# A change to a kernel

A Trainium2 kernel in raw Bass. Each change is traced through the code before it is run; then its result is given, and at the end why.

## The inputs

From the reference program:

~~~python
D_MODEL = 1024
BATCH = 1
SEQ = 256
DEPTH = 2
DEC_BATCH = 8
DEC_SEQ = 4
PAST_LEN = 2048
PAGE_SIZE = 128
GLA_HEADS = 4
GLA_DK = D_MODEL // 2
GLA_DV = D_MODEL
GLA_HDK = GLA_DK // GLA_HEADS
GLA_HDV = GLA_DV // GLA_HEADS
GLA_GATE_RANK = 16
GLA_TAU = 16.0
GLA_CHUNK = 64
GLA_SPLITS = [GLA_DK, 2 * GLA_DK, 2 * GLA_DK + GLA_DV, 2 * GLA_DK + 2 * GLA_DV]
GLA_IN = 2 * GLA_DK + 2 * GLA_DV + GLA_GATE_RANK
D_RNN = 1280
RG_BLOCKS = 8
RG_BLOCK = D_RNN // RG_BLOCKS
CONV_W = 4
RG_C = 8.0
PEER_HEADS = 8
PEER_NKEYS = 128
PEER_N = PEER_NKEYS * PEER_NKEYS
PEER_DQ = 256
PEER_DHALF = PEER_DQ // 2
PEER_TOPK = 16
PEER_TOKEN_BLOCK = 256
EPS = 1e-6
N_GLA = (DEPTH + 1) // 2
N_RG = DEPTH // 2
kernel_name = 'hybrid_gla_rglru_peer_step'
~~~

The reference program's inputs, by name, type and shape:

~~~text
x_prompt: float32 [1, 256, 1024]
x_sample: float32 [8, 4, 1024]
c_prompt: float32 [1, 1024]
c_sample: float32 [8, 1024]
state_gla: float32 [1, 8, 4, 128, 256]
state_rglru_h: float32 [1, 8, 1280]
state_rglru_conv: float32 [1, 8, 3, 1280]
ada_w: float32 [2, 1024, 6144]
ada_b: float32 [2, 6144]
norm_mix_g: float32 [2, 1024]
norm_ffn_g: float32 [2, 1024]
gla_w_in: float32 [1, 1024, 3088]
gla_w_gate2: float32 [1, 16, 512]
gla_b_gate: float32 [1, 512]
gla_onorm_g: float32 [1, 256]
gla_w_out: float32 [1, 1024, 1024]
rg_w_in: float32 [1, 1024, 2560]
rg_conv_w: float32 [1, 4, 1280]
rg_conv_b: float32 [1, 1280]
rg_w_a: float32 [1, 8, 160, 160]
rg_b_a: float32 [1, 1280]
rg_w_x: float32 [1, 8, 160, 160]
rg_b_x: float32 [1, 1280]
rg_lambda: float32 [1, 1280]
rg_w_out: float32 [1, 1280, 1024]
peer_w_q: float32 [2, 1024, 2048]
peer_sub_keys: float32 [2, 8, 2, 128, 128]
peer_u: float32 [2, 16384, 1024]
peer_v: float32 [2, 16384, 1024]
final_norm_g: float32 [1024]
~~~

## The kernel

This version passes the check below. Parts that the changes do not touch are left out, as marked.

~~~python
from contextlib import ExitStack
import concourse.bass as bass
from concourse import mybir
F32 = mybir.dt.float32
F32R = mybir.dt.float32r
U32 = mybir.dt.uint32
BF16 = mybir.dt.bfloat16
ALU = mybir.AluOpType
ACT = mybir.ActivationFunctionType
AX_X = mybir.AxisListType.X
P = 128
D = 1024
KD = D // P
SEQ = 256
NB, NT = 8, 4
T = SEQ + NB * NT
NSEQ = 1 + NB
EPS = 1e-6
HEADS, HDV = 4, 256
CH = 64
NCH = SEQ // CH
TAU = 16.0
RANK = 16
DR = 1280
RT = DR // P
PH, TOPK, NKEY = 8, 16, 128
SLOTS = PH * TOPK
GROUPS = SEQ // 2
LATE = GROUPS // 2
EARLY = NKEY - LATE
POOL_LOWS = 56
PICKS = PH // 4 * TOPK
GRING = 3
GUSES = [len(range(b, 2 * PICKS, GRING)) for b in range(GRING)]
def spread(first, step):
    at = {}
# ... lines 37 to 43 left out
RING = 4
PAR_COLS = {}
_at = 0
for _name, _n in (("ada_b", 96), ("mix_g", 16), ("ffn_g", 16), ("final_g", 8), ("b_gate", 4), ("onorm_g", 2),
                  ("lam", RT), ("b_a", RT), ("b_x", RT), ("conv_w", 4 * RT), ("conv_b", RT)):
# ... lines 49 to 53 left out
for _name, _n in (("ident", 128), ("iota", 128), ("keep", T), ("causal", CH), ("sample_causal", 32), ("seq_mask", NB)):
    CON_COLS[_name] = (_at, _at + _n)
    _at += _n
CON_N = _at
# ... lines 58 to 65 stand in the diff
ADA_FIRST = 5
U0_ITEMS = []
for _c in range(NKEY):
# ... lines 69 to 76 left out
MIX_ITEMS = []
# ... lines 78 to 83 stand in the diff
U_LOADS = (len(U0_ITEMS), NKEY)
STREAM, SPLIT, LOWS, BANKED, RAW = {}, {}, {}, {}, {}
# ... lines 86 to 95 stand in the diff
    return at % RING, (STREAM[f"uv{lay}"] // RING + at // RING + 1) * 16
# ... lines 97 to 102 stand in the diff
def ada_job(c):
    for n, b in enumerate(ADA_BODIES):
# ... lines 105 to 107 left out
def build_step(nc, xt, ct, par, con, ada, gla_in, w_lr, w_gate2, gla_out, wq, keys, u_tab, u_rows, v_tab, rg_in, gates,
               rg_out, rg_tail, gla_state, h_state, conv_state,
               y_out, gla_p_out, gla_s_out, h_out, conv_p_out, conv_s_out):
    with ExitStack() as ctx:
        def sb(name, shape, dt=F32):
            return ctx.enter_context(nc.sbuf_tensor(name, shape, dt))
        def sem(name):
            return ctx.enter_context(nc.semaphore(name))
        hid_hi = sb("hid_hi", [P, KD, T], F32R)
        hid_lo = sb("hid_lo", [P, KD, T], F32R)
        raw = sb("raw", [P, RING, D])
# ... lines 119 to 123 left out
        sel_i = sb("sel_i", [P, 2, T])
# ... lines 125 to 133 left out
        def area(at, *dims, dt=F32, parts=P):
            n = 1
            for d in dims:
                n *= d
            v = arena[0:parts, at:at + n]
            if dt != F32:
                v = v.bitcast(dt)
            if len(dims) == 2:
                return v.rearrange("p (a b) -> p a b", a=dims[0])
            if len(dims) == 3:
                return v.rearrange("p (a b c) -> p a b c", a=dims[0], b=dims[1])
            return v
# ... lines 146 to 182 left out
        xb = area(0, RT, T)
        yb = area(2880, RT, T)
        xc = area(5760, RT, T)
        g_r = area(8640, RT, T)
        g_i = area(11520, RT, T)
        av = area(14400, RT, T)
        mult = xb
        xs = area(17280, RT, NB, 7)
        h0 = area(17840, RT, NB)
        conv0 = area(17920, RT, NB, 3)
# ... lines 193 to 198 stand in the diff
        mix_r = area(8640, KD, T)
# ... lines 200 to 208 left out
        slot = area(19328, 3, SLOTS)
# ... lines 210 to 218 left out
        oh_b = w_lo[:, 0, 0:512].rearrange("p (g t n) -> p g t n", g=2, t=2)
# ... lines 220 to 223 left out
        def pcol(name, a=0, b=None):
            lo, hi = PAR_COLS[name]
            return parm[:, lo + a:hi if b is None else lo + b]
# ... lines 227 to 230 left out
        pu = ctx.enter_context(nc.psum_tensor("pu", [P, 4, 512], F32))
        pm = ctx.enter_context(nc.psum_tensor("pm", [P, 4, 512], F32))
        raw_full = [sem(f"raw_full{s}") for s in range(RING)]
# ... lines 234 to 239 left out
        lo_done = sem("lo_done")
        split_used = sem("split_used")
        raw_used = sem("raw_used")
        gate_used = sem("gate_used")
        pu_evac = sem("pu_evac")
# ... lines 245 to 250 left out
        smp_low = sem("smp_low")
# ... lines 252 to 279 left out
        (lr_ready, lrt_ready, z_ready, absz_ready, minz_ready, log_ready, cum_ready, exps_ready, dend_ready,
         edend_ready, ke_ready, q_ready, qk_ready, tr_ready, tr_evac, sc_ready, sc_masked, qm_zero, qm_ready,
         kem_ready, os_ready, os_evac, o_ready, o_evac, ds_ready, s_new, st_in, st_used, stn_ready, st_out,
         omean_ready, oroot_ready, oinv_ready, osc_ready, otr_ready, og_ready, og_low, gla_p_done) = [sem(n) for n in (
            "lr_ready", "lrt_ready", "z_ready", "absz_ready", "minz_ready", "log_ready", "cum_ready", "exps_ready",
            "dend_ready", "edend_ready", "ke_ready", "q_ready", "qk_ready", "tr_ready", "tr_evac", "sc_ready",
# ... lines 286 to 303 stand in the diff
        TR_AFTER = {4: 1, 5: 2, 6: 3, 7: 4, 8: 6, 9: 5, 10: 9, 11: 10, 12: 11, 13: 13}
        O_BANK = [3, 2, 3, 2]
        OG_ORDER = [0, 2, 1, 3, 4, 5, 6, 7]
# ... lines 307 to 320 stand in the diff
        def mix_src(at):
            kind, c = MIX_ITEMS[at]
            return ada[c] if kind == "ada" else gla_in[c]
        def mix_freed(eng, at):
            kind, c = MIX_ITEMS[at]
            if kind == "ada":
# ... lines 327 to 332 stand in the diff
            for n in range(KD):
                sp_.dma_start(first_w[:, 2 * n:2 * n + 2, :], ada[2 * n:2 * n + 2].rearrange("c p d -> p c d")).then_inc(
                    first_in[n], 16)
            for n, name in enumerate(order):
                total = counts[name]
# ... lines 338 to 347 stand in the diff
                if name[:2] == "wq":
                    sp_.wait_ge(x_ready, KD + 2 * KD * int(name[2]))
                    sp_.dma_start(x_keep, x).then_inc(x_out, 16)
                if name == "gla_in":
# ... lines 352 to 361 stand in the diff
                        for at in range(RING, len(U0_ITEMS)):
                            kind, c = U0_ITEMS[at - RING]
                            if kind == "ada":
                                sp_.wait_ge(raw_used, c + 1)
                            else:
                                freed(sp_, name, c, first_half=c < POOL_LOWS)
                            kind, c = U0_ITEMS[at]
                            src = ada[c] if kind == "ada" else u_tab[0, c]
# ... lines 370 to 399 left out
        def _(pool):
            def norm_samples(n, lay, j_shift):
                h_s = hid[:, :, SEQ:T].rearrange("p k (b t) -> p k b t", b=NB)
                x_s = x[:, :, SEQ:T].rearrange("p k (b t) -> p k b t", b=NB)
                root_s = root[:, SEQ:T].rearrange("p (b t) -> p b t", b=NB).unsqueeze(1).to_broadcast([P, KD, NB, NT])
                coef_s = coef[:, :, 1:NSEQ].unsqueeze(3).to_broadcast([P, KD, NB, NT])
                shift_s = mod[:, lay, j_shift, :, 1:NSEQ].unsqueeze(3).to_broadcast([P, KD, NB, NT])
                pool.wait_ge(coef_ready, n + 1)
                pool.wait_ge(sum_ready, n + 1)
                pool.tensor_tensor(h_s, x_s, coef_s, ALU.mult).then_inc(smp_own, 1)
                pool.wait_ge(inv_ready, n + 1)
                pool.wait_ge(smp_own, 2 * n + 1)
                pool.tensor_tensor(h_s, h_s, root_s, ALU.mult).then_inc(smp_own, 1)
                pool.wait_ge(smp_own, 2 * n + 2)
                if n == 0:
                    pool.wait_ge(mod_ready, 2)
                pool.tensor_tensor(h_s, h_s, shift_s, ALU.add).then_inc(smp_ready, 1)
                pool.wait_ge(hh_ready, HIGH_BEFORE[NORM_OF[n]] + 3)
                pool.tensor_tensor(hid_lo[:, :, SEQ:T], hid[:, :, SEQ:T], hid_hi[:, :, SEQ:T].bitcast(F32),
                                   ALU.subtract).then_inc(smp_low, 1)
            def peer_pool(lay):
# ... lines 421 to 458 left out
                def firsts(i, first):
                    for r in range(2):
# ... lines 461 to 466 left out
                        pool.tensor_tensor(oh_lo[:, r], oh_eq[:, r], w_l, ALU.mult).then_inc(oh_ready, 1)
                firsts(0, True)
                with pool.Fori(1, GROUPS // 2) as i:
                    firsts(i, False)
# ... lines 471 to 480 stand in the diff
            pool.wait_ge(qm_zero, 1)
# ... lines 482 to 500 left out
            pool.wait_ge(w_ready, NKEY)
            pool.memset(ones, 1.0).then_inc(ones_set, 1)
            pool.dma_start(h0, h_state).then_inc(rg_side, 16)
# ... lines 504 to 513 stand in the diff
            peer_pool(1)
            pool.wait_ge(w_ready, 2 * NKEY)
            pool.memset(ones, 1.0).then_inc(ones_set, 1)
            pool.wait_ge(outs_done, 16 * 3)
# ... lines 518 to 520 left out
        def _(act):
            own = [0]
            def link(ins):
                own[0] += 1
                ins.then_inc(act_own, 1)
                act.wait_ge(act_own, own[0])
# ... lines 527 to 554 left out
            def high(s4, s2, full):
                act.wait_ge(raw_full[s4], full)
                act.activation(w_hi[:, s2, :], raw[:, s4, :], ACT.Copy).then_inc(hi_done, 1)
            def project(name, dest):
                total, m0, n0 = counts[name], SPLIT[name], STREAM[name]
                def group(i, first):
                    for s in range(2 if first else 0, 4):
                        act.wait_ge(split_used, i * 4 + (m0 + s - 1))
                        if not (first and s < 2):
                            act.activation(dest[:, i * 4 + (s - 2), :], pu[:, (s - 2) % 4, 0:T], ACT.Copy).then_inc(pu_evac, 1)
                        high(s, s % 2, i * 16 + (n0 // RING + 1) * 16)
                group(0, True)
                if total > 4:
                    with act.Fori(1, total // 4) as i:
                        group(i, False)
                for s in range(2):
                    act.wait_ge(split_used, m0 + total - 1 + s)
                    act.activation(dest[:, total - 2 + s, :], pu[:, 2 + s, 0:T], ACT.Copy).then_inc(pu_evac, 1)
# ... lines 573 to 598 left out
            def out_ahead(name):
                for c in range(2):
                    act.wait_ge(split_used, SPLIT[name] + c - 1)
                    high(c, c, (STREAM[name] // RING + 1) * 16)
# ... lines 603 to 613 left out
            def peer(lay):
# ... lines 615 to 646 left out
                def u_early_ada(c):
                    act.wait_ge(split_used, m0 + c - 1)
                    slot, full = u_load(0, c)
# ... lines 650 to 653 left out
                def second_hot(i, s, first):
# ... lines 655 to 666 stand in the diff
                        act.wait_ge(split_used, i * 4 + (m0 + EARLY + s - 1))
                        if first and s < 2:
                            gelu(EARLY - 2 + s, s - 2)
# ... lines 670 to 730 left out
                else:
# ... lines 732 to 738 left out
                    with act.Fori(1, LATE // 4) as i:
                        u_late(i, False)
# ... lines 741 to 746 stand in the diff
# ... lines 747 to 849 left out
# ... lines 850 to 890 stand in the diff
# ... lines 891 to 896 left out
        def _(pe):
            mm = pe.matmul
            def three(out, cols, kk, r_hi, r_lo, s, n_k, stop=True):
                s2 = s % 2
                mm(out, w_hi[:, s2, cols], r_hi, start=(kk == 0), stop=False)
                mm(out, w_hi[:, s2, cols], r_lo, start=False, stop=False)
                return mm(out, w_lo[:, s2, cols], r_hi, start=False, stop=(stop and kk == n_k - 1))
            def chunk(out, s2):
                for kk in range(KD):
                    last = three(out, slice(kk * P, kk * P + P), kk, hid_hi[:, kk, :], hid_lo[:, kk, :], s2, KD)
                return last
# ... lines 908 to 968 left out
            def peer(lay):
# ... lines 970 to 1020 left out
                def u_late(i, s, first):
                    pe.wait_ge(hi_done, i * 4 + (m0 + EARLY + s + 1))
                    if first:
                        pe.wait_ge(pu_evac, u0 + EARLY + s - 3)
                    else:
                        pe.wait_ge(u_prod, i * 4 + (lay * LATE + s - 3))
# ... lines 1027 to 1034 stand in the diff
                            pe.wait_ge(w_made, g - 1)
                        for t in range(2):
                            mm(pm[:, 2 + r, t * P:t * P + P], oh_b[:, r, t, :], oh_hi[:, r, t, :], start=True, stop=False)
# ... lines 1038 to 1289 left out
            peer(0)
# ... lines 1291 to 1318 stand in the diff
                if o < 4:
# ... lines 1320 to 1330 stand in the diff
            for kk in (KD - 2, KD - 1):
# ... lines 1332 to 1337 left out
        def _(dve):
            own = [0]
            tt_, ts, stt = dve.tensor_tensor, dve.tensor_scalar, dve.scalar_tensor_tensor
            def link(ins):
                own[0] += 1
                ins.then_inc(vec, 1)
                dve.wait_ge(vec, own[0])
            def bc(v, *shape):
                for axis in range(len(v.shape), len(shape)):
                    v = v.unsqueeze(axis)
                return v.to_broadcast(list(shape))
            def samples(v):
                return v[:, :, SEQ:T].rearrange("p k (b t) -> p k b t", b=NB)
            def low(m, s4, s2, l2=None):
                dve.wait_ge(hi_done, m + 1)
                tt_(w_lo[:, s2 if l2 is None else l2, :], raw[:, s4, :], w_hi[:, s2, :].bitcast(F32), ALU.subtract).then_inc(lo_done, 1)
            def lows(name, first=0):
                for c in range(first, 4):
                    low(SPLIT[name] + c, c, c % 2)
                if counts[name] > 4:
                    with dve.Fori(1, counts[name] // 4) as i:
                        for s in range(4):
                            low(i * 4 + (SPLIT[name] + s), s, s % 2)
            def next_low(n, c):
                low(SPLIT[NORM_OF[n]] + c, mix_load("w", c)[0] if n == 0 else c, c)
            def moving_low(src, name):
                dve.wait_ge(hh_ready, HIGH_BEFORE[name] + 1)
                tt_(hid_lo[:], src, hid_hi[:].bitcast(F32), ALU.subtract).then_inc(hl_ready, 1)
# ... lines 1366 to 1439 left out
            def mods(first, last):
                for g in range(first, last):
                    dve.wait_ge(ada_tr, 2 * g + 2)
                    by_half = "p (part half) b -> p part half b"
                    turned = pu[:, ADA_BANK[g], 2 * P:4 * P].rearrange("p (half part b) -> p part half b", half=2, part=4)
                    j = 1 - g if g < 2 else g
# ... lines 1446 to 1451 stand in the diff
                dve.wait_ge(s_evac, lay * 9 + (4, 8, 9)[tt])
# ... lines 1453 to 1486 left out
            def peer(lay):
# ... lines 1488 to 1509 left out
                numbers = iota.unsqueeze(1).to_broadcast([P, 2, NKEY])
# ... lines 1511 to 1520 stand in the diff
                def product(tile, s):
                    one = acts[:, bass.ds(tile, 1), :]
                    tt_(one, one, pu[:, s % 4, 0:SEQ].unsqueeze(1), ALU.mult).then_inc(u_prod, 1)
                def u_late(i, s, slot, first=False, final=False):
# ... lines 1525 to 1530 left out
                    for r in range(2):
                        if not final:
                            dve.wait_ge(oh_ready, i * 8 + (g0 + 2 * s + r + 1))
# ... lines 1534 to 1541 stand in the diff
                            dve.wait_ge(u_prod, i * 4 + (l0 + s))
# ... lines 1543 to 1552 left out
                def sample_step(c):
# ... lines 1554 to 1563 left out
                    for n in MIX_ADD_AT.get(c, ()):
                        if n:
# ... lines 1566 to 1568 left out
                            tt_(mix_acc, mix_acc, picked[(PICKS + n) % GRING], ALU.add).then_inc(mix_added, 1)
                for r in range(2):
                    first_hot(0, r, r)
# ... lines 1572 to 1578 stand in the diff
                        u_late(0, n, u_load(0, EARLY + n)[0], first=(n == 0), final=(n == LATE - 1))
# ... lines 1580 to 1589 left out
                dve.wait_ge(w_made, g0 + GROUPS)
                dve.wait_ge(u_gelu, l0 + LATE)
                product(NKEY - 1, 3)
# ... lines 1593 to 1598 stand in the diff
                dve.wait_ge(s_mix, lay + 1)
                by_seq = "p k (b t) -> p k b t"
                part = area(33792, KD, NB * NT)
# ... lines 1602 to 1746 left out
            m0, cw = SPLIT["rg_in"], pcol("conv_w")
            def conv_tile(o):
                dve.wait_ge(pu_evac, BANKED["rg_in"] + o + 1)
                link(ts(xc[:, o, :], xb[:, o, :], cw[:, 3 * RT + o:3 * RT + o + 1], pcol("conv_b", o, o + 1),
                        ALU.mult, ALU.add))
                for tap in range(3):
# ... lines 1753 to 1807 stand in the diff
            for kk in range(KD):
                stt(hid[:, kk, :], x[:, kk, :], pcol("final_g", kk, kk + 1), root, ALU.mult, ALU.mult).then_inc(out_ready, 1)
# ... lines 1810 to 1819 left out
        kk, n = a.shape[0] // P, a.shape[1] // P
# ... lines 1821 to 1838 left out
    gates = np.zeros((8, P, 8, P), np.float32)
    for n, name in enumerate(("rg_w_a", "rg_w_x")):
        for sg in range(2):
# ... lines 1842 to 1889 left out
~~~

## The check

Each version is built for the chip and then run in the instruction-level simulator with its race detector on. The run must end, and the outputs must be finite and agree with the reference within bounds. A version can fail by a data race, a semaphore race, a deadlock, NaN or inf, wrong values, a read of memory that it has not written, or a refusal by the build. The simulator fills memory that was never written with NaN and refuses most reads of bytes that still belong to an earlier tile. The race detector takes semaphore waits and drains, with what follows from them, as order. Queue order serves between TensorE's matmuls and transposes, except in the row-tile case below; on another engine it does not order a compute instruction's write after an earlier compute instruction's read, whatever the distance. It also counts as data races, when nothing orders them, two engines on one PSUM bank and 32-partition quadrant, reads included; two matmuls from different row tiles of one tiling mode into one bank and quadrant; and two Pool instructions in which different Q7 cores both read or both write the same 16 partitions, the cores being counted from each operand's start partition. A wait on an engine's compute instruction covers its earlier compute instructions. Most reads of SBUF or PSUM bytes last written under another tensor's name are refused, padding included.

## Change 1, to the kernel above

~~~diff
--- before.py
+++ after.py
@@ -58,8 +58,8 @@
 GATE_PAIRS = [[(0, 0), (1, 0), (0, 1), (1, 1), (2, 1), (1, 2), (2, 2), (3, 2)],
               [(2, 3), (3, 3), (4, 3), (3, 4), (4, 4)]]
 SEGMENTS = [("ada_a", 16, "raw"), ("gla_in", 24, "split"), ("gla_out", 8, "split"),
-            ("wq0", 16, "split"), ("uv0", 256, "split"), ("rg_in", 16, "split"), ("gates", 8, "raw"),
-            ("rg_in2", 4, "split"), ("rg_out", 8, "split"), ("wq1", 16, "split"), ("uv1", 256, "split")]
+            ("wq0", 16, "split"), ("uv0", 256, "split"), ("rg_in", 20, "split"),
+            ("rg_out", 8, "split"), ("wq1", 16, "split"), ("uv1", 256, "split")]
 ADA_BODIES = (8, 24, 40, 64, 80, 96, 112)
 ADA_AT = (0, 1, 3, 4, 6, 7, 9, 10)
 ADA_ROW, ADA_TURN, ADA_BIAS = (12, 14), (12, 14), 15
@@ -78,6 +78,10 @@
 for _c in range(24):
     MIX_ITEMS += [("w", _c)] + [("ada", _a) for _a in MIX_ADA[_c]]
 MIX_AT = {item: at for at, item in enumerate(MIX_ITEMS)}
+RG_PLAN = [("w", _c) for _c in range(13)] + [("g", 0)] + [("w", _c) for _c in range(13, 18)] + [("g", 1), ("w", 18), ("w", 19)]
+RG_ITEMS = ([("w", _c) for _c in range(15)] + [("g", _c) for _c in range(4)] + [("w", _c) for _c in range(15, 20)]
+            + [("g", _c) for _c in range(4, 8)])
+RG_AT = {item: at for at, item in enumerate(RG_ITEMS)}
 ADA_BANK = (0, 1, 2, 3, 2)
 MIX_ROW = {7: (2, 0), 9: (2, 1), 13: (3, 0), 15: (3, 1), 18: (4, 0), 19: (4, 1)}
 MIX_MODS = {10: 2, 16: 3, 20: 4}
@@ -86,10 +90,10 @@
 _n = _m = _l = _u = _r = 0
 for _name, _c, _kind in SEGMENTS:
     STREAM[_name], SPLIT[_name], LOWS[_name], BANKED[_name], RAW[_name] = _n, _m, _l, _u, _r
-    _n += {"ada_a": 0, "gla_in": len(MIX_ITEMS), "uv0": len(U0_ITEMS) + NKEY}.get(_name, _c)
+    _n += {"ada_a": 0, "gla_in": len(MIX_ITEMS), "rg_in": len(RG_ITEMS), "uv0": len(U0_ITEMS) + NKEY}.get(_name, _c)
     _m += _c if _kind == "split" else 0
     _l += (_c - POOL_LOWS if _name[:2] == "uv" else _c) if _kind == "split" else 0
-    _u += 0 if _name[:3] == "ada" else {"uv0": EARLY, "uv1": EARLY, "gates": 2 * RT, "gla_out": 0, "rg_out": 0}.get(_name, _c)
+    _u += 0 if _name[:3] == "ada" else {"uv0": EARLY, "uv1": EARLY, "gla_out": 0, "rg_out": 0}.get(_name, _c)
     _r += _c if _name[:3] == "ada" else 0
 def u_load(lay, c):
     at = U0_AT["u", c] if lay == 0 else c
@@ -97,6 +101,9 @@
 def mix_load(kind, c):
     at = MIX_AT[kind, c]
     return at % RING, (STREAM["gla_in"] // RING + at // RING + 1) * 16
+def rg_load(kind, c):
+    at = RG_AT[kind, c]
+    return at % RING, (STREAM["rg_in"] // RING + at // RING + 1) * 16
 def ada_load(a):
     at = U0_AT["ada", a]
     return at % RING, (STREAM["uv0"] // RING + at // RING + 1) * 16
@@ -193,6 +200,9 @@
         tail = area(18160, 2, D)
         sp = area(21056, 9, RT)
         tmp_s = area(20320, RT, NB, NT)
+        tap_s = area(21152, RT, NB, NT)
+        HALF = RT // 2
+        HG_POOL = 5
         hl_out = area(20640, RT, NSEQ)
         cs_out = area(20736, RT, NB, 3)
         cp_out = area(20976, RT, 3)
@@ -286,18 +296,20 @@
             "sc_masked", "qm_zero", "qm_ready", "kem_ready", "os_ready", "os_evac", "o_ready", "o_evac", "ds_ready",
             "s_new", "st_in", "st_used", "stn_ready", "st_out", "omean_ready", "oroot_ready", "oinv_ready",
             "osc_ready", "otr_ready", "og_ready", "og_low", "gla_p_done")]
-        (rg_side, conv_ready, tanh_ready, exp_a_ready, sqrt_ready, sp_ready, gelu_y, lame_ready, hs_ready, hg_ready) = [
-            sem(n) for n in ("rg_side", "conv_ready", "tanh_ready", "exp_a_ready", "sqrt_ready", "sp_ready", "gelu_y",
-                             "lame_ready", "hs_ready", "hg_ready")]
+        (rg_side, conv_vec, conv_own, conv_ready, tanh_ready, exp_a_ready, sqrt_ready, sp_ready, gelu_y, lame_ready, hs_ready,
+         gate_evac, gx_ready, h_ready, hg_pool, hg_ready) = [
+            sem(n) for n in ("rg_side", "conv_vec", "conv_own", "conv_ready", "tanh_ready", "exp_a_ready", "sqrt_ready",
+                             "sp_ready", "gelu_y", "lame_ready", "hs_ready", "gate_evac", "gx_ready", "h_ready", "hg_pool",
+                             "hg_ready")]
         (key_in, s_ready, s_evac, shift_ready, exp_ready, slot_ready, slot_t, sel_ready, oh_ready, oh_used,
-         eq_ready, ob_act, ob_vec, abs_done, w_made, wh_ready, w_ready, lo_pool, ada_row_ready, ada_tr, mod_ready,
+         eq_ready, ob_act, abs_done, w_made, wh_ready, w_ready, lo_pool, ada_row_ready, ada_tr, mod_ready,
          out_ready, outs_done) = [sem(n) for n in (
             "key_in", "s_ready", "s_evac", "shift_ready", "exp_ready", "slot_ready", "slot_t", "sel_ready",
-            "oh_ready", "oh_used", "eq_ready", "ob_act", "ob_vec", "abs_done", "w_made", "wh_ready",
+            "oh_ready", "oh_used", "eq_ready", "ob_act", "abs_done", "w_made", "wh_ready",
             "w_ready", "lo_pool", "ada_row_ready", "ada_tr", "mod_ready", "out_ready", "outs_done")]
-        LOW_BEFORE = {"gla_in": 0, "gla_out": KD, "wq0": 2 * KD, "rg_in": 3 * KD, "rg_out": 4 * KD, "wq1": 4 * KD + 1}
+        LOW_BEFORE = {"gla_in": 0, "gla_out": KD, "wq0": 2 * KD, "rg_in": 3 * KD, "rg_out": 4 * KD, "wq1": 5 * KD}
         HIGH_BEFORE = {"gla_in": 0, "gla_out": KD + 1, "wq0": 2 * KD + 2, "rg_in": 3 * KD + 3, "rg_out": 4 * KD + 4,
-                       "wq1": 4 * KD + 5}
+                       "wq1": 5 * KD + 4}
         TR = [("v0", 0, 2), ("v0", 1, 3), ("v0", 2, 0), ("v0", 3, 1), ("ke", 0, 2), ("kes", 0, 3), ("ke", 1, 0), ("ke", 2, 1),
               ("ke", 3, 3), ("v1", 0, 2), ("vs", 0, 3), ("v1", 1, 2), ("v1", 2, 3), ("v1", 3, 2)]
         TR_KE_LAST, TR_VS = 8, 10
@@ -307,14 +319,12 @@
         OG_AT = [OG_ORDER.index(kk) for kk in range(KD)]
         NORM_OF = {0: "gla_in", 1: "wq0", 2: "rg_in", 3: "wq1"}
         srcs = {"gla_out": gla_out,
-                "wq0": wq[0], "wq1": wq[1], "rg_in": rg_in[0:16], "rg_in2": rg_in[16:20], "gates": gates, "rg_out": rg_out}
+                "wq0": wq[0], "wq1": wq[1], "rg_out": rg_out}
         counts = {name: c for name, c, _ in SEGMENTS}
         order = [name for name, _, _ in SEGMENTS[1:]]
         GATE_OUTS = [3, 5]
         def freed(eng, name, c, first_half=False):
-            if name == "gates":
-                eng.wait_ge(gate_used, 5 * (c // 2) + GATE_OUTS[c % 2])
-            elif first_half:
+            if first_half:
                 eng.wait_ge(lo_pool, c + (int(name[2]) * POOL_LOWS + 1))
             else:
                 eng.wait_ge(lo_done, c + (LOWS[name] + 1 - (POOL_LOWS if name[:2] == "uv" else 0)))
@@ -327,6 +337,15 @@
                 eng.wait_ge(raw_used, c + 1)
             else:
                 eng.wait_ge(lo_done, LOWS["gla_in"] + c + 1)
+        def rg_src(at):
+            kind, c = RG_ITEMS[at]
+            return gates[c] if kind == "g" else rg_in[c]
+        def rg_freed(eng, at):
+            kind, c = RG_ITEMS[at]
+            if kind == "g":
+                eng.wait_ge(gate_used, 5 * (c // 2) + GATE_OUTS[c % 2])
+            else:
+                eng.wait_ge(lo_done, LOWS["rg_in"] + c + 1)
         block = ctx.enter_context(nc.Block())
         @block.sync
         def _(sp_):
@@ -338,10 +357,14 @@
                 for s in range(RING):
                     if n and order[n - 1] == "gla_in":
                         mix_freed(sp_, len(MIX_ITEMS) - RING + s)
+                    elif n and order[n - 1] == "rg_in":
+                        rg_freed(sp_, len(RG_ITEMS) - RING + s)
                     elif n:
                         freed(sp_, order[n - 1], counts[order[n - 1]] - RING + s)
                     if name == "gla_in":
                         src = mix_src(s)
+                    elif name == "rg_in":
+                        src = rg_src(s)
                     else:
                         src = u_tab[int(name[2]), s] if name[:2] == "uv" else srcs[name][s]
                     sp_.dma_start(raw[:, s, :], src).then_inc(raw_full[s], 16)
@@ -352,10 +375,10 @@
                     for at in range(RING, len(MIX_ITEMS)):
                         mix_freed(sp_, at - RING)
                         sp_.dma_start(raw[:, at % RING, :], mix_src(at)).then_inc(raw_full[at % RING], 16)
-                elif name == "gates":
-                    for c in range(RING, total):
-                        freed(sp_, name, c - RING)
-                        sp_.dma_start(raw[:, c % RING, :], srcs[name][c]).then_inc(raw_full[c % RING], 16)
+                elif name == "rg_in":
+                    for at in range(RING, len(RG_ITEMS)):
+                        rg_freed(sp_, at - RING)
+                        sp_.dma_start(raw[:, at % RING, :], rg_src(at)).then_inc(raw_full[at % RING], 16)
                 elif name[:2] == "uv":
                     lay = int(name[2])
                     if lay == 0:
@@ -471,10 +494,9 @@
                 for n in range(GRING, 2 * PICKS):
                     pick(n)
             pool.memset(ones, 1.0).then_inc(ones_set, 1)
-            pool.wait_ge(raw_used, 2 * KD)
+            norm_samples(0, 0, 0)
             for b in range(NB):
                 pool.dma_start(s_in[:, b, :], gla_state[b]).then_inc(st_in, 16)
-            norm_samples(0, 0, 0)
             pool.wait_ge(exps_ready, 2)
             pool.wait_ge(dend_ready, 1)
             pool.memset(area(6912, NB * (P + NT)), 0.0).then_inc(qm_zero, 1)
@@ -504,10 +526,41 @@
             pool.dma_start(conv0, conv_state).then_inc(rg_side, 16)
             pool.dma_start(tail, rg_tail).then_inc(rg_side, 16)
             norm_samples(2, 1, 0)
+            def tap_w(tap):
+                return pcol("conv_w")[:, tap * RT:(tap + 1) * RT].unsqueeze(2).unsqueeze(3).to_broadcast([P, RT, NB, NT])
+            def samples(v):
+                return v[:, :, SEQ:T].rearrange("p k (b t) -> p k b t", b=NB)
+            pool.wait_ge(rg_side, 48)
+            pool.tensor_copy(xs[:, :, :, 0:3], conv0).then_inc(conv_own, 1)
+            pool.wait_ge(pu_evac, BANKED["rg_in"] + RT)
+            pool.tensor_copy(xs[:, :, :, 3:7], samples(xb)).then_inc(conv_own, 1)
+            pool.wait_ge(conv_own, 2)
+            pool.tensor_tensor(tap_s, xs[:, :, :, 0:4], tap_w(0), ALU.mult).then_inc(conv_own, 1)
+            pool.tensor_tensor(tmp_s, xs[:, :, :, 1:5], tap_w(1), ALU.mult).then_inc(conv_own, 1)
+            pool.wait_ge(conv_own, 4)
+            pool.tensor_tensor(tap_s, tap_s, tmp_s, ALU.add).then_inc(conv_own, 1)
+            pool.wait_ge(conv_own, 5)
+            pool.tensor_tensor(tmp_s, xs[:, :, :, 2:6], tap_w(2), ALU.mult).then_inc(conv_own, 1)
+            pool.wait_ge(conv_own, 6)
+            pool.tensor_tensor(tap_s, tap_s, tmp_s, ALU.add).then_inc(conv_own, 1)
+            pool.wait_ge(conv_own, 7)
+            pool.tensor_copy(cs_out, xs[:, :, :, 4:7]).then_inc(conv_own, 1)
+            pool.tensor_copy(cp_out, xb[:, :, SEQ - 3:SEQ]).then_inc(conv_own, 1)
+            pool.wait_ge(conv_vec, 1)
+            pool.tensor_tensor(samples(xc), samples(xc), tap_s, ALU.add).then_inc(conv_ready, 1)
+            pool.wait_ge(conv_own, 9)
+            pool.dma_start(conv_s_out, cs_out).then_inc(outs_done, 16)
+            pool.dma_start(conv_p_out, cp_out).then_inc(outs_done, 16)
+            pool.wait_ge(conv_ready, 1)
+            for o in range(RT):
+                pool.wait_ge(gate_evac, RT + o + 1)
+                pool.tensor_tensor(g_i[:, o, :], g_i[:, o, :], xc[:, o, :], ALU.mult).then_inc(gx_ready, 1)
+            pool.wait_ge(gelu_y, 1)
+            pool.wait_ge(h_ready, 1)
+            for o in range(HG_POOL):
+                pool.tensor_tensor(yb[:, o, :], yb[:, o, :], g_r[:, o, :], ALU.mult).then_inc(hg_pool, 1)
             pool.wait_ge(hs_ready, 1)
             pool.dma_start(h_out, hl_out).then_inc(outs_done, 16)
-            pool.dma_start(conv_s_out, cs_out).then_inc(outs_done, 16)
-            pool.dma_start(conv_p_out, cp_out).then_inc(outs_done, 16)
             pool.wait_ge(split_used, SPLIT["wq1"])
             pool.dma_start(key, keys[1]).then_inc(key_in, 16)
             norm_samples(3, 1, 3)
@@ -655,12 +708,12 @@
                     for r in range(2):
                         if not (first and s == 0):
                             act.wait_ge(oh_used, i * 8 + (g0 + 2 * s + r - 1))
-                        for t in range(1 - r, 2):
+                        for t in range(2):
                             last = act.activation(oh_b[:, r, t, :], iota, ACT.Abs, scale=-1.0,
                                                   bias=sel_i[:, 1, bass.ds(i * 16 + (4 * s + 2 * r + t), 1)])
                         last.then_inc(abs_done, 1)
                         act.wait_ge(abs_done, i * 8 + (g0 + 2 * s + r + 1))
-                        act.activation(oh_b[:, r, 1 - r:2, :], oh_b[:, r, 1 - r:2, :].bitcast(F32), ACT.Relu, bias=1.0,
+                        act.activation(oh_b[:, r], oh_b[:, r].bitcast(F32), ACT.Relu, bias=1.0,
                                        scale=-1.0).then_inc(ob_act, 1)
                 def u_late(i, first):
                     for s in range(4):
@@ -741,6 +794,10 @@
                 for c in range(NKEY):
                     v_step(c)
                     sample_step(c)
+                    if lay == 0 and c == 121:
+                        act.activation(sp[:, 1, :], pcol("lam"), ACT.Abs).then_inc(lame_ready, 1)
+                        act.wait_ge(lame_ready, 1)
+                        act.activation(sp[:, 1, :], sp[:, 1, :], ACT.Exp, scale=-1.0).then_inc(lame_ready, 1)
                 for half in range(2):
                     act.wait_ge(v_bank, lay * 3 + 2 * half + 1)
                     act.activation(v_tok_out[:, 2 * half, :], pm[:, 2 * half, :], ACT.Copy).then_inc(v_evac_act, 1)
@@ -850,41 +907,57 @@
             norm_root(2)
             act.wait_ge(mod_ready, 12)
             norm_high(2, 1, 0)
-            act.activation(sp[:, 1, :], pcol("lam"), ACT.Abs).then_inc(lame_ready, 1)
-            act.wait_ge(lame_ready, 1)
-            act.activation(sp[:, 1, :], sp[:, 1, :], ACT.Exp, scale=-1.0).then_inc(lame_ready, 1)
-            rows = area(0, 2 * RT, T)
-            project("rg_in", rows)
-            m2, full2 = SPLIT["rg_in2"], (STREAM["rg_in2"] // RING + 1) * 16
-            for gate, (dst, bias) in enumerate(((g_r, "b_a"), (g_i, "b_x"))):
+            rows, m_rg = area(0, 2 * RT, T), SPLIT["rg_in"]
+            def rg_evac(c):
+                act.wait_ge(split_used, m_rg + c + 1)
+                act.activation(rows[:, c, :], pu[:, c % 4, 0:T], ACT.Copy if c < 18 else ACT.Gelu_apprx_tanh).then_inc(pu_evac, 1)
+            def rg_step(c):
+                rg_evac(c - 2)
+                at, full = rg_load("w", c)
+                high(at, c % 2, full)
+            def sigmoids(gate, dst, bias):
                 for o in range(RT):
                     act.wait_ge(gate_used, gate * RT + o + 1)
-                    act.activation(dst[:, o, :], pu[:, (gate * RT + o) % 4, 0:T], ACT.Sigmoid,
-                                   bias=pcol(bias, o, o + 1)).then_inc(pu_evac, 1)
-                    if gate and o >= RT - 2:
-                        high(o - RT + 2, o - RT + 2, full2)
+                    act.activation(dst[:, o, :], pm[:, (gate * RT + o) % 4, 0:T], ACT.Sigmoid,
+                                   bias=pcol(bias, o, o + 1)).then_inc(gate_evac, 1)
+            def tanhs(first, last):
+                for o in range(first, last):
+                    act.activation(mult[:, o, :], g_r[:, o, :], ACT.Tanh, scale=sp[:, 7, o:o + 1]).then_inc(tanh_ready, 1)
+            for c in range(2, 15):
+                rg_step(c)
+            sigmoids(0, g_r, "b_a")
             act.wait_ge(sp_ready, 1)
-            act.wait_ge(pu_evac, BANKED["gates"] + 2 * RT)
+            act.wait_ge(gate_evac, RT)
+            tanhs(0, 5)
+            rg_step(15)
+            tanhs(5, 8)
+            rg_step(16)
+            tanhs(8, RT)
+            rg_step(17)
             for o in range(RT):
-                last = act.activation(mult[:, o, :], g_r[:, o, :], ACT.Tanh, scale=sp[:, 7, o:o + 1])
-            last.then_inc(tanh_ready, 1)
-            for s in (2, 3):
-                act.wait_ge(split_used, m2 + s - 1)
-                act.activation(rows[:, 14 + s, :], pu[:, s - 2, 0:T], ACT.Copy).then_inc(pu_evac, 1)
-                high(s, s % 2, full2)
-            for o in range(RT):
-                last = act.activation(av[:, o, :], g_r[:, o, :], ACT.Exp, scale=sp[:, 8, o:o + 1])
-            last.then_inc(exp_a_ready, 1)
-            for s in (2, 3):
-                act.wait_ge(split_used, m2 + s + 1)
-                act.activation(rows[:, 16 + s, :], pu[:, s, 0:T], ACT.Copy).then_inc(pu_evac, 1)
-            act.wait_ge(tanh_ready, 1)
-            act.activation(mult, mult, ACT.Sqrt).then_inc(sqrt_ready, 1)
-            act.wait_ge(pu_evac, BANKED["rg_in2"] + 4)
-            act.activation(yb, yb, ACT.Gelu_apprx_tanh).then_inc(gelu_y, 1)
-            out_ahead("rg_out")
-            act.wait_ge(hg_ready, 1)
-            act.activation(hid_hi[:], yb[:, 0:KD, :], ACT.Copy).then_inc(hh_ready, 1)
+                act.activation(av[:, o, :], g_r[:, o, :], ACT.Exp, scale=sp[:, 8, o:o + 1]).then_inc(exp_a_ready, 1)
+            rg_step(18)
+            act.wait_ge(tanh_ready, RT)
+            for half in range(2):
+                tiles = slice(half * HALF, half * HALF + HALF)
+                act.activation(mult[:, tiles, :], mult[:, tiles, :], ACT.Sqrt).then_inc(sqrt_ready, 1)
+            rg_step(19)
+            sigmoids(1, g_i, "b_x")
+            act.wait_ge(pu_evac, BANKED["rg_in"] + 18)
+            act.activation(yb[:, 0:8, :], yb[:, 0:8, :], ACT.Gelu_apprx_tanh).then_inc(gelu_y, 1)
+            rg_evac(18)
+            full_out = (STREAM["rg_out"] // RING + 1) * 16
+            high(0, 0, full_out)
+            rg_evac(19)
+            act.wait_ge(split_used, SPLIT["rg_out"])
+            for kk in range(KD):
+                if kk == 2:
+                    high(1, 1, full_out)
+                if kk < HG_POOL:
+                    act.wait_ge(hg_pool, kk + 1)
+                else:
+                    act.wait_ge(hg_ready, kk - HG_POOL + 1)
+                act.activation(hid_hi[:, kk, :], yb[:, kk, :], ACT.Copy).then_inc(hh_ready, 1)
             project_out("rg_out", 3)
             norm_root(3)
             norm_high(3, 1, 3)
@@ -1027,8 +1100,6 @@
                     u_high(s % 4)
                     for r in range(2):
                         g = i * 8 + (g0 + 2 * s + r)
-                        if r == 0:
-                            pe.wait_ge(ob_vec, i * 4 + (lay * LATE + s + 1))
                         pe.wait_ge(ob_act, g + 1)
                         pe.wait_ge(oh_ready, g + 1)
                         if not (first and s == 0):
@@ -1291,28 +1362,37 @@
             pe.wait_ge(ones_set, 2)
             for kk in range(KD):
                 square_sum(2, kk)
-            project("rg_in", 2)
-            pe.wait_ge(conv_ready, 1)
-            for c in range(8):
-                gate, sg, part = c // 4, c // 2 % 2, c % 2
-                pe.wait_ge(raw_full[c % 4], (STREAM["gates"] // RING + 1 + c // 4) * 16)
-                pairs = GATE_PAIRS[part]
-                for n, (src, dst) in enumerate(pairs):
-                    o = gate * RT + sg * 5 + dst
-                    first = n == 0 or pairs[n - 1][1] != dst
-                    done = n == len(pairs) - 1 or pairs[n + 1][1] != dst
-                    if first:
-                        pe.wait_ge(pu_evac, BANKED["gates"] + o - 3)
-                    last = mm(pu[:, o % 4, 0:T], raw[:, c % 4, n * P:n * P + P], xc[:, sg * 5 + src, :],
-                              start=first, stop=done)
-                    if done:
-                        last.then_inc(gate_used, 1)
-            for c in range(4):
-                pe.wait_ge(lo_done, LOWS["rg_in2"] + c + 1)
-                pe.wait_ge(pu_evac, BANKED["rg_in2"] + c - 3)
-                chunk(pu[:, c, 0:T], c % 2).then_inc(split_used, 1)
-            pe.wait_ge(hh_ready, HIGH_BEFORE["rg_out"] + 1)
-            pe.wait_ge(hl_ready, LOW_BEFORE["rg_out"] + 1)
+            pe.wait_ge(smp_low, 3)
+            def rg_chunk(c):
+                pe.wait_ge(lo_done, LOWS["rg_in"] + c + 1)
+                pe.wait_ge(pu_evac, BANKED["rg_in"] + c - 3)
+                for kk in range(KD):
+                    if c == 0:
+                        pe.wait_ge(hl_ready, LOW_BEFORE["rg_in"] + kk + 1)
+                    last = three(pu[:, c % 4, 0:T], slice(kk * P, kk * P + P), kk, hid_hi[:, kk, :], hid_lo[:, kk, :], c, KD)
+                last.then_inc(split_used, 1)
+            def rg_gate(gate):
+                pe.wait_ge(conv_ready, 1)
+                for c in range(4 * gate, 4 * gate + 4):
+                    sg, part = c // 2 % 2, c % 2
+                    slot, full = rg_load("g", c)
+                    pe.wait_ge(raw_full[slot], full)
+                    pairs = GATE_PAIRS[part]
+                    for n, (src, dst) in enumerate(pairs):
+                        o = gate * RT + sg * HALF + dst
+                        first = n == 0 or pairs[n - 1][1] != dst
+                        done = n == len(pairs) - 1 or pairs[n + 1][1] != dst
+                        if first and o >= 4:
+                            pe.wait_ge(gate_evac, o - 3)
+                        last = mm(pm[:, o % 4, 0:T], raw[:, slot, n * P:n * P + P], xc[:, sg * HALF + src, :],
+                                  start=first, stop=done)
+                        if done:
+                            last.then_inc(gate_used, 1)
+            for kind, c in RG_PLAN:
+                if kind == "w":
+                    rg_chunk(c)
+                else:
+                    rg_gate(c)
             pe.wait_ge(rg_side, 48)
             for o in range(KD):
                 pe.wait_ge(lo_done, LOWS["rg_out"] + o + 1)
@@ -1320,11 +1400,14 @@
                     pe.wait_ge(pu_evac, BANKED["rg_out"] + o - 3)
                 else:
                     pe.wait_ge(x_ready, 2 * KD + o - 3)
+                for kk in range(KD):
+                    if o == 0:
+                        pe.wait_ge(hl_ready, LOW_BEFORE["rg_out"] + kk + 1)
+                    three(pu[:, o % 4, 0:T], slice(kk * P, kk * P + P), kk, hid_hi[:, kk, :], hid_lo[:, kk, :], o, KD, stop=False)
+                if o == 0:
+                    pe.wait_ge(hg_ready, RT - HG_POOL)
                 for e in range(2):
-                    mm(pu[:, o % 4, 0:T], tail[:, e, o * P:o * P + P], yb[:, KD + e, :], start=(e == 0), stop=False)
-                for kk in range(KD):
-                    last = three(pu[:, o % 4, 0:T], slice(kk * P, kk * P + P), kk + 1, hid_hi[:, kk, :],
-                                 hid_lo[:, kk, :], o % 2, KD + 1)
+                    last = mm(pu[:, o % 4, 0:T], tail[:, e, o * P:o * P + P], yb[:, KD + e, :], start=False, stop=(e == 1))
                 last.then_inc(split_used, 1)
                 if o >= 2:
                     square_sum(3, o - 2)
@@ -1446,6 +1529,20 @@
                     tt_(mod[:, j // 6, j % 6].rearrange(by_half, half=2), turned[:, :, :, 0:NSEQ],
                         bc(pcol("ada_b", j * KD, j * KD + KD), P, KD, NSEQ).rearrange(by_half, half=2),
                         ALU.add).then_inc(mod_ready, 1)
+            def decay_scale():
+                dve.wait_ge(lame_ready, 2)
+                link(ts(sp[:, 2, :], sp[:, 1, :], 2.0, None, ALU.add))
+                link(dve.reciprocal(sp[:, 2, :], sp[:, 2, :]))
+                link(tt_(sp[:, 3, :], sp[:, 1, :], sp[:, 2, :], ALU.mult))
+                link(tt_(sp[:, 4, :], sp[:, 3, :], sp[:, 3, :], ALU.mult))
+                link(ts(sp[:, 5, :], sp[:, 4, :], 1.0 / 17, 1.0 / 15, ALU.mult, ALU.add))
+                for odd in (13, 11, 9, 7, 5, 3, 1):
+                    link(tt_(sp[:, 5, :], sp[:, 5, :], sp[:, 4, :], ALU.mult))
+                    link(ts(sp[:, 5, :], sp[:, 5, :], 1.0 / odd, None, ALU.add))
+                link(tt_(sp[:, 5, :], sp[:, 5, :], sp[:, 3, :], ALU.mult))
+                link(ts(sp[:, 6, :], pcol("lam"), -4.0, 0.0, ALU.mult, ALU.max))
+                link(stt(sp[:, 7, :], sp[:, 5, :], 8.0, sp[:, 6, :], ALU.mult, ALU.add))
+                ts(sp[:, 8, :], sp[:, 7, :], -2.0, None, ALU.mult).then_inc(sp_ready, 1)
             def route(lay, tt):
                 heads_n = PH if tt < 2 else 2
                 slots_n = heads_n * TOPK
@@ -1511,10 +1608,6 @@
                 def first_hot(i, g, r):
                     tt_(oh_eq[:, r], numbers, sel_i[:, 0, bass.ds(i * 16 + 2 * g, 2)].unsqueeze(2).to_broadcast([P, 2, NKEY]),
                         ALU.is_equal).then_inc(eq_ready, 1)
-                def second_hot(i, g, r):
-                    tt_(oh_b[:, r, 0, :].unsqueeze(1), numbers[:, 0:1],
-                        sel_i[:, 1, bass.ds(i * 16 + 2 * g, 1)].unsqueeze(2).to_broadcast([P, 1, NKEY]),
-                        ALU.is_equal).then_inc(ob_vec, 1)
                 def times_g(i, g, r):
                     two = acts[:, :, bass.ds(i * 16 + 2 * g, 2)]
                     tt_(two, two, pm[:, 2 + r, 0:256].rearrange("p (t i) -> p i t", t=2), ALU.mult).then_inc(w_made, 1)
@@ -1534,8 +1627,6 @@
                             first_hot(i, 2 * s + r + 2, r)
                     for r in range(2):
                         dve.wait_ge(oh_used, i * 8 + (g0 + 2 * s + r + 1))
-                        if not final and r == 0:
-                            second_hot(i, 2 * s + r + 2, r)
                         if first:
                             dve.wait_ge(pu_evac, u0 + EARLY)
                         elif r == 0:
@@ -1572,7 +1663,6 @@
                 for c in range(POOL_LOWS, EARLY):
                     low(m0 + c, u_load(0, c)[0] if lay == 0 else c % 4, c % 2)
                 dve.wait_ge(split_used, m0 + EARLY - 1)
-                second_hot(0, 0, 0)
                 dve.wait_ge(preset, lay + 1)
                 if lay == 0:
                     for n in range(LATE):
@@ -1593,6 +1683,8 @@
                 for c in range(NKEY):
                     v_step(c)
                     sample_step(c)
+                    if lay == 0 and c == 122:
+                        decay_scale()
                 dve.wait_ge(x_back, 16 * (lay + 1))
                 if lay == 0:
                     dve.wait_ge(mod_ready, 12)
@@ -1753,55 +1845,57 @@
                     back = 3 - tap
                     link(stt(xc[:, o, back:SEQ], xb[:, o, 0:SEQ - back], cw[:, tap * RT + o:tap * RT + o + 1],
                              xc[:, o, back:SEQ], ALU.mult, ALU.add))
-            for c in range(16):
-                if c >= 2:
-                    low(m0 + c, c % 4, c % 2)
+            def rg_low(c):
+                low(m0 + c, rg_load("w", c)[0], c % 2)
+            for c in range(2, 15):
+                rg_low(c)
                 if 3 <= c < 3 + RT:
                     conv_tile(c - 3)
-            dve.wait_ge(rg_side, 48)
-            dve.tensor_copy(xs[:, :, :, 0:3], conv0)
-            link(dve.tensor_copy(xs[:, :, :, 3:7], samples(xb)))
-            for tap in range(3):
-                link(tt_(tmp_s, xs[:, :, :, tap:tap + 4], bc(cw[:, tap * RT:(tap + 1) * RT], P, RT, NB, NT), ALU.mult))
-                link(tt_(samples(xc), samples(xc), tmp_s, ALU.add))
-            dve.tensor_copy(cs_out, xs[:, :, :, 4:7])
-            dve.tensor_copy(cp_out, xb[:, :, SEQ - 3:SEQ]).then_inc(conv_ready, 1)
-            dve.wait_ge(lame_ready, 2)
-            link(ts(sp[:, 2, :], sp[:, 1, :], 2.0, None, ALU.add))
-            link(dve.reciprocal(sp[:, 2, :], sp[:, 2, :]))
-            link(tt_(sp[:, 3, :], sp[:, 1, :], sp[:, 2, :], ALU.mult))
-            link(tt_(sp[:, 4, :], sp[:, 3, :], sp[:, 3, :], ALU.mult))
-            link(ts(sp[:, 5, :], sp[:, 4, :], 1.0 / 17, 1.0 / 15, ALU.mult, ALU.add))
-            for odd in (13, 11, 9, 7, 5, 3, 1):
-                link(tt_(sp[:, 5, :], sp[:, 5, :], sp[:, 4, :], ALU.mult))
-                link(ts(sp[:, 5, :], sp[:, 5, :], 1.0 / odd, None, ALU.add))
-            link(tt_(sp[:, 5, :], sp[:, 5, :], sp[:, 3, :], ALU.mult))
-            link(ts(sp[:, 6, :], pcol("lam"), -4.0, 0.0, ALU.mult, ALU.max))
-            link(stt(sp[:, 7, :], sp[:, 5, :], 8.0, sp[:, 6, :], ALU.mult, ALU.add))
-            ts(sp[:, 8, :], sp[:, 7, :], -2.0, None, ALU.mult).then_inc(sp_ready, 1)
-            lows("rg_in2")
-            dve.wait_ge(pu_evac, BANKED["gates"] + 2 * RT)
-            link(tt_(g_i, g_i, xc, ALU.mult))
-            dve.wait_ge(exp_a_ready, 1)
-            dve.wait_ge(sqrt_ready, 1)
-            link(stt(mult, av, 1.0, mult, ALU.add, ALU.mult))
-            dve.memset(av[:, :, 0:1], 0.0)
-            link(dve.memset(mult[:, :, 0:1], 1.0))
-            link(tt_(mult, mult, g_i, ALU.mult))
-            a0, b0 = samples(av)[:, :, :, 0], samples(mult)[:, :, :, 0]
-            link(tt_(h0, a0, h0, ALU.mult))
-            link(tt_(b0, b0, h0, ALU.add))
-            link(dve.memset(a0, 0.0))
-            link(dve.tensor_tensor_scan(g_r.rearrange("p a t -> p (a t)"), av.rearrange("p a t -> p (a t)"),
-                                        mult.rearrange("p a t -> p (a t)"), 0.0, ALU.mult, ALU.add))
+                if c == 2 + RT:
+                    dve.engine_nop().then_inc(conv_vec, 1)
+            for c in range(15, 20):
+                rg_low(c)
+            def recur(half):
+                tiles = slice(half * HALF, half * HALF + HALF)
+                a, m, xi, h = av[:, tiles, :], mult[:, tiles, :], g_i[:, tiles, :], g_r[:, tiles, :]
+                dve.wait_ge(exp_a_ready, HALF * half + HALF)
+                dve.wait_ge(sqrt_ready, half + 1)
+                link(stt(m, a, 1.0, m, ALU.add, ALU.mult))
+                dve.memset(a[:, :, 0:1], 0.0)
+                link(dve.memset(m[:, :, 0:1], 1.0))
+                dve.wait_ge(gx_ready, HALF * half + HALF)
+                link(tt_(m, m, xi, ALU.mult))
+                a0, b0, h_in = samples(a)[:, :, :, 0], samples(m)[:, :, :, 0], h0[:, tiles, :]
+                link(tt_(h_in, a0, h_in, ALU.mult))
+                link(tt_(b0, b0, h_in, ALU.add))
+                link(dve.memset(a0, 0.0))
+                flat = "p a t -> p (a t)"
+                dve.tensor_tensor_scan(h.rearrange(flat), a.rearrange(flat), m.rearrange(flat), 0.0, ALU.mult,
+                                       ALU.add).then_inc(h_ready, 1)
+            recur(0)
+            recur(1)
+            low(SPLIT["rg_out"], 0, 0)
+            dve.wait_ge(h_ready, 2)
+            dve.wait_ge(gelu_y, 1)
+            def times_h(o):
+                if o >= 8:
+                    dve.wait_ge(pu_evac, BANKED["rg_in"] + RT + o + 1)
+                tt_(yb[:, o, :], yb[:, o, :], g_r[:, o, :], ALU.mult).then_inc(hg_ready, 1)
+            def turned_low(kk):
+                dve.wait_ge(hh_ready, HIGH_BEFORE["rg_out"] + kk + 1)
+                tt_(hid_lo[:, kk, :], yb[:, kk, :], hid_hi[:, kk, :].bitcast(F32), ALU.subtract).then_inc(hl_ready, 1)
+            times_h(5)
+            for kk in range(3):
+                turned_low(kk)
+                if kk < 2:
+                    times_h(6 + kk)
+            low(SPLIT["rg_out"] + 1, 1, 1)
+            for kk in range(3, KD):
+                turned_low(kk)
+            for o in (8, 9):
+                times_h(o)
             dve.tensor_copy(hl_out[:, :, 0:1], g_r[:, :, SEQ - 1:SEQ])
             dve.tensor_copy(hl_out[:, :, 1:NSEQ], samples(g_r)[:, :, :, NT - 1]).then_inc(hs_ready, 1)
-            dve.wait_ge(gelu_y, 1)
-            tt_(yb, yb, g_r, ALU.mult).then_inc(hg_ready, 1)
-            dve.wait_ge(hg_ready, 1)
-            for c in range(2):
-                low(SPLIT["rg_out"] + c, c, c)
-            moving_low(yb[:, 0:KD, :], "rg_out")
             out_rows("rg_out", 3, 1, 2)
             peer(1)
             norm_inverse(4)
~~~

### Trace

**Step 1. Hunks in order.**
- Segments: `rg_in` becomes 20 chunks; `gates` and `rg_in2` go. `RG_ITEMS` gives 28 raw-ring loads, `RG_PLAN` the PE order.
- STREAM, BANKED and `rg_load` are adapted.
- `tap_s` is added at arena 21152.
- Semaphores: `conv_vec`, `conv_own`, `gate_evac`, `gx_ready`, `h_ready`, `hg_pool` come; `ob_vec` goes. LOW/HIGH bases for `wq1` change.
- SP gets `rg_src`/`rg_freed`.
- Pool: the `raw_used` wait is removed, `norm_samples(0)` moves; Pool takes the sample convolution, g_i*xc and five h products.
- ACT: both halves of `oh_b`; `lam` prework at v step 121; a new RG schedule.
- PE: no `ob_vec` wait; gates go to `pm`; the tail goes last in `rg_out`.
- DVE: `decay_scale` at v step 122, no `second_hot`, `recur` by halves, per-tile lows.

**Step 2. Raw ring.** w0..w14 sit at 0..14, g0..g3 at 15..18, w15..w19 at 19..23, g4..g7 at 24..27. Load 19 (w15, slot 3) waits for g0: `gate_used` 3. Load 23 (w19) waits for low 15, load 27 (g7) for low 19. `GATE_PAIRS` finish 3 and then 2 outputs, matching `GATE_OUTS = [3, 5]`. `rg_out` slot 0 waits for g4: 5*2+3 = 13. The 28 loads keep `STREAM["rg_out"]` on the same ring phase.

**Step 3. Can PE gate 0 deadlock?** PE runs w0..w12, then needs `conv_ready` and g0..g3. g3 (18) waits for low 14, and high 14 sits in `rg_step(14)`, whose evacuation waits for chunk 12, already issued. Convolution tile 9 needs `pu_evac` base+10, made at `rg_step(11)`; DVE then signals `conv_vec`. No cycle forms.

**Step 4. Gate 1.** It follows w17. g7 needs low 19; high 19 is in `rg_step(19)`, needing chunk 17. ACT work ahead of it (tanh, Exp, Sqrt) needs only gate 0 and `sp_ready`. DVE issues lows 15..19 before `recur(0)`, so the wait on `gx_ready` cannot hold them back. Closed.

**Step 5. PSUM.** Evacuations run 0..12, 13..17 in steps 15..19, then 18 and 19: 20 increments, equal to the new BANKED count. From c = 4 on, chunk c waits for base+c-3, so its bank is free. `rg_out` o=0 waits for base+17, the evacuation of chunk 16 in bank 0. Gate output o uses `pm` bank o%4 and waits for `gate_evac` o-3; o=10 waits for 7. Earlier `pm` readers precede `conv_ready` through ACT's and DVE's queues and the semaphores after them.

**Step 6. Pool convolution.** `conv_own` counts: two copies 1, 2; products 3, 4; add 5; product 6; add 7; output copies 8, 9. `tmp_s` is rewritten only after wait 5, `tap_s` after waits 4 and 6, and the `xc` add follows wait 7 and `conv_vec`. The DVE convolution ends in a `link`, so `conv_vec` covers complete writes. All operands start at partition 0, so each Q7 core keeps its own 16 partitions. They are SBUF, as the Trainium skill's PSUM page demands for GpSimd. `tap_s` spans 21152..21472; `sp` ends at 21146.

**Step 7. `mult` aliases `xb`.** Does tanh overwrite columns Pool still reads? `cp_out` is copied before the Pool instruction that signals `conv_ready`; PE waits for that before any gate, and ACT waits for `gate_used`. The order holds.

**Step 8. Removed DVE wait on `rg_side`.** `h0` is now read in `recur` after `gx_ready`, signalled by Pool after its own `pool.wait_ge(rg_side, 48)`. Closed transitively.

**Step 9. Recurrence.** Half 0 waits for `exp_a_ready` 5, `sqrt_ready` 1, `gx_ready` 5; half 1 for 10, 2, 10. Reads of the old g_r by tanh and Exp precede `exp_a_ready`. The zero at column 0 of each tile resets the scan, so splitting into halves keeps the values. `h_ready` 1 covers tiles 0..4, exactly the Pool products; DVE waits for 2 before tile 5.

**Step 10. hid and yb.** ACT waits for `split_used` at `SPLIT["rg_out"]` before overwriting `hid_hi`. `hg_pool` 1..5 serves kk 0..4, `hg_ready` 1..3 serves 5..7. DVE issues `times_h` 5..7 before the lows for kk 3 and up, so ACT and DVE advance. Tiles 8 and 9 get Gelu straight from PSUM, and DVE waits for base+19 and base+20. PE waits for `hg_ready` 5 before the tail. The first high-low matmul starts the group and e=1 stops it. `rg_out` now makes KD increments on `hh_ready` and `hl_ready`: 4*KD+4+KD = 5*KD+4, and 5*KD. Both match.

**Step 11. `hl_out` copies moved after the products.** The old `dve.wait_ge(hg_ready, 1)` that also covered them is gone. They read `g_r` at 8640, and `mix_r` starts there too. Would `out_rows` write `mix_r` without a wait on the copies? PE's wait for `hg_ready` 5 does not cover them. The body of `out_rows` and all uses of `mix_r` are left out, so a write there is not established; this stays a residual risk.

**Step 12. Removed `raw_used` wait.** `s_in` loads now follow `norm_samples(0)`, which waits for `mod_ready` 2. That comes from `ada_tr` 4, the turned rows of both modulation halves; the rows presumably sum over the 16 first chunks, so the first weights have been consumed. The PE row lines are left out, but the data dependency points that way.

**Step 13. `second_hot` on ACT.** ACT already wrote t=1 for r=0 and both t for r=1 under the same waits; t=0 joins them. Index 4s+2r+t is token 2g+t, as DVE used. One `abs_done` per group covers both Abs writes before Relu. PE's `ob_act` covers t=0, and `oh_ready` descends from a DVE `first_hot` after routing. Nothing else hung on `ob_vec`.

**Step 14. Early `sp`.** ACT writes at v step 121 and DVE at 122, after `lame_ready` 2. If the activations start at arena 0, `sp` lies in tile 82, long consumed. Placement of `v_tok_out` is left out, so a later overwrite is not shown.

**Step 15. Weighing.** No printed line yields a fault: ring order, counts and aliases close. The riskiest new access is Pool's and DVE's work on memory shared with `xb` and `g_r`; the `conv_ready` to `gate_used` chain and `exp_a_ready` close those. The `hl_out` read against a possible `mix_r` write is the main remaining doubt, and would appear as a data race. The forecast is a pass.

Verdict before the run: it passes the check (chance of passing: 64 in 100).

### Result

The version passed the check. It also gave the right result on a Trainium2 chip.

## Why change 1 passed

A near version deadlocked:

~~~text
DeadlockException: Deadlock detected!
simulate(): machine quiescent with 40 timeline(s) still parked — deadlock:
  core 0 I-12999: parked on SemWait { wait: SyncWait { sync_type: semaphore, id: 214, ant_name: Some("gate_evac"), wait_mode: sem_ge_imm, wait_value: Some(1), wait_reg: None }, receive_overhead_ns: 29 }
  core 0 I-1617: parked on SemWait { wait: SyncWait { sync_type: semaphore, id: 214, ant_name: Some("gate_evac"), wait_mode: sem_ge_imm, wait_value: Some(11), wait_reg: None }, receive_overhead_ns: 35 }
[cut]
~~~

From that version to this one:

~~~diff
--- before.py
+++ after.py
@@ -80,7 +80,6 @@
 MIX_AT = {item: at for at, item in enumerate(MIX_ITEMS)}
 RG_PLAN = [("w", _c) for _c in range(13)] + [("g", 0)] + [("w", _c) for _c in range(13, 18)] + [("g", 1), ("w", 18), ("w", 19)]
-RG_ITEMS = []
-for _kind, _c in RG_PLAN:
-    RG_ITEMS += [("w", _c)] if _kind == "w" else [("g", 4 * _c + _n) for _n in range(4)]
+RG_ITEMS = ([("w", _c) for _c in range(15)] + [("g", _c) for _c in range(4)] + [("w", _c) for _c in range(15, 20)]
+            + [("g", _c) for _c in range(4, 8)])
 RG_AT = {item: at for at, item in enumerate(RG_ITEMS)}
 ADA_BANK = (0, 1, 2, 3, 2)
@@ -1855,5 +1854,5 @@
                 if c == 2 + RT:
                     dve.engine_nop().then_inc(conv_vec, 1)
-            for c in range(15, 19):
+            for c in range(15, 20):
                 rg_low(c)
             def recur(half):
@@ -1875,5 +1874,4 @@
                                        ALU.add).then_inc(h_ready, 1)
             recur(0)
-            rg_low(19)
             recur(1)
             low(SPLIT["rg_out"], 0, 0)
~~~

The weak spot is the raw ring around gate 0. PE waits for `gate_evac` 1 at output 4, and ACT makes it in `sigmoids(0, g_r, "b_a")`, queued behind `rg_step(14)`, whose `high` needs w14 in the ring.

The near version loaded in `RG_PLAN` order: g0..g3 at 13..16, w13 at 17, w14 at 18. Load 18 reuses g1's slot, so `rg_freed` asks `gate_used` 5. g0 yields three outputs; g1 yields outputs 3 and 4, and output 4 needs `gate_evac` 1. ACT awaited w14, SP awaited g1, PE awaited ACT. The message shows waits for 1, which in the printed lines only PE's output 4 asks for, and 11, which with PE held there is Pool's first `RT + o + 1`; the ACT and SP waits follow from the code, as the rest is cut. A similar cycle awaited w19 at 27: g5 freed means `gate_used` 15, and output 14 needs `gate_evac` 11 (not run).

The new `RG_ITEMS` puts w0..w14 ahead of the gates. w14 reuses w10's slot, so ACT reaches its sigmoids without any gate output. w15..w19 before g4..g7 does the same for gate 1: w19 at 23 waits for low 15, and no load queued before it waits for a gate 1 output.

The rule comes from the code: a slot refill must not await a consumer that awaits an instruction queued behind use of that refill.

The trace in hindsight. The forecast was right. Steps 2 to 4 decided it: the positions, w14 ahead of the gates, break the cycle the near version met, and g3 awaiting low 14 forms no new one, as `rg_step(14)` needs of PE only chunk 12. Step 3 never spelled out output 4's wait for `gate_evac` 1, the exact link in the message. Step 11 left `out_rows` against the `hl_out` reads open; step 12 rested on unprinted PE rows and step 14 on an assumed layout of the activations and an unprinted `v_tok_out`. The pass shows no race or wrong value there in the simulated run; the hidden lines still do not say why. The right chip result shows the values held on that run.

To carry over. When two streams with different consumers share a ring, trace for each refill the release of its slot's previous item, through PSUM evacuation, to the evacuating engine's queue; load order need not equal the consumer's order.
